# Transformer block with gated FFNs and a delta-rule plus convolution mixer

A Trainium2 kernel in Tile, and a series of changes to it. Each change is traced through the code, then its result is given.

The kernel carries 512 rows of width 1024, in four 128-row tiles, through a gated FFN, a mixer, the `w_out` projection and a second gated FFN. `wblock` loads each weight block by DMA and splits it into an F32R pair, and `mm3` sums three matmuls per product in PSUM. The mixer runs convolution channels beside a chunked delta-rule recurrence: `prep`, `scores` and `solve` build the operands for each pair of head blocks, and `chain` walks eight chunks and hands each half to `head_out`. PSUM is one pool with tags `A` and `B` of four slots each, and a single `ht` slot passes from `ht` to `ht2`, `mix` and `ht3`. Tile generates the semaphores and the waits for slots from the reads and writes of each tile.

## The inputs

The reference program's inputs, by name, type and shape:

~~~text
x: float32 [1, 512, 1024]
ffn1_norm_pre: float32 [1, 1024]
ffn1_norm_post: float32 [1, 1024]
ffn1_w_gu: float32 [1, 1024, 5632]
ffn1_w_down: float32 [1, 2816, 1024]
mix_norm_pre: float32 [1, 1024]
mix_norm_post: float32 [1, 1024]
w_in: float32 [1, 1024, 2816]
shift_mu: float32 [1, 1792]
w_up: float32 [1, 64, 512]
w0: float32 [1, 512]
a_up: float32 [1, 64, 512]
a0: float32 [1, 512]
g_up: float32 [1, 128, 512]
k_k: float32 [1, 512]
k_a: float32 [1, 512]
r_k: float32 [1, 8, 64]
gn_w: float32 [1, 512]
gn_b: float32 [1, 512]
conv_dw: float32 [1, 31, 512]
conv_b: float32 [1, 512]
conv_ln_w: float32 [1, 512]
conv_ln_b: float32 [1, 512]
w_out: float32 [1, 1024, 1024]
ffn2_norm_pre: float32 [1, 1024]
ffn2_norm_post: float32 [1, 1024]
ffn2_w_gu: float32 [1, 1024, 5632]
ffn2_w_down: float32 [1, 2816, 1024]
~~~

## The kernel

This version passes the check below.

~~~python
import math
from contextlib import ExitStack, contextmanager
import concourse.bass as bass
from concourse import mybir
from concourse.masks import make_identity
from concourse._compat import with_exitstack
F32 = mybir.dt.float32
F32R = mybir.dt.float32r
I32 = mybir.dt.int32
BF16 = mybir.dt.bfloat16
AF = mybir.ActivationFunctionType
ALU = mybir.AluOpType
AX = mybir.AxisListType
PSUM = bass.MemoryType.PSUM
DRAM = bass.MemoryType.DRAM
P = 128
D = 1024
SEQ = 512
NT = SEQ // P
KD = D // P
DFF = 2816
NF = DFF // P
RMS_EPS = 1e-6
class Ctx:
    pass
def rsqrt_small(c, v, tag, scale=1.0):
    nc = c.nc
    n = v.shape[-1]
    p = v.shape[0]
    y = c.sm.tile([P, n], F32, name="rs_y", tag=f"rsy{n}", bufs=4)[:p]
    w = c.sm.tile([P, n], F32, name="rs_w", tag=f"rsw{n}", bufs=4)[:p]
    nc.vector.tensor_scalar(y.bitcast(I32), v.bitcast(I32), -0.5, float(0x5F3759DF), ALU.mult, ALU.add)
    for i in range(3):
        if n == 1:
            nc.vector.scalar_tensor_tensor(w, y, v, y, ALU.mult, ALU.mult)
        else:
            nc.vector.tensor_tensor(w, y, y, ALU.mult)
            nc.vector.tensor_tensor(w, w, v, ALU.mult)
        s = scale if i == 2 else 1.0
        nc.vector.tensor_scalar(w, w, -0.5 * s, 1.5 * s, ALU.mult, ALU.add)
        nc.vector.tensor_tensor(y, y, w, ALU.mult)
    return y
def wblock(c, i, hi=None, lo=None):
    nc = c.nc
    raw = c.wp.tile([P, 1024], F32, name="wraw", tag="raw", bufs=c.nraw)
    nc.sync.dma_start(raw, c.A["w"][i])
    if hi is None:
        hi = c.wp.tile([P, 1024], F32R, name="whi", tag="hi", bufs=c.nhl)
        lo = c.wp.tile([P, 1024], F32R, name="wlo", tag="lo", bufs=c.nhl)
    nc.scalar.copy(hi, raw)
    nc.vector.tensor_tensor(lo, raw, hi, ALU.subtract)
    return hi, lo
def mm3(nc, out, lh, ll, rh, rl, start, stop):
    nc.tensor.matmul(out, lhsT=lh, rhs=rh, start=start, stop=False)
    nc.tensor.matmul(out, lhsT=ll, rhs=rh, start=False, stop=False)
    nc.tensor.matmul(out, lhsT=lh, rhs=rl, start=False, stop=stop)
def row_ms(c, parts, n, eps):
    nc = c.nc
    s = c.sm.tile([P, len(parts)], F32, name="ms_s", tag=f"mss{len(parts)}", bufs=4)
    for i, a in enumerate(parts):
        j = c.sm.tile([P, 1024], BF16, name="ms_j", tag="msj", bufs=1)
        nc.scalar.activation(j[:, : a.shape[-1]], a, AF.Square, accum_out=s[:, i : i + 1])
    v = c.sm.tile([P, 1], F32, name="ms_v", tag="msv", bufs=4)
    if len(parts) == 2:
        nc.vector.tensor_tensor(v, s[:, 0:1], s[:, 1:2], ALU.add)
        nc.vector.tensor_scalar(v, v, 1.0 / n, eps, ALU.mult, ALU.add)
    else:
        nc.vector.tensor_scalar(v, s, 1.0 / n, eps, ALU.mult, ALU.add)
    return v
def pre_norm(c, t, x, gpre, ht):
    nc = c.nc
    v = row_ms(c, [x], D, RMS_EPS)
    y = rsqrt_small(c, v, "pre")
    xn = c.qp.tile([P, D], F32, name="xn", tag="q4")
    nc.gpsimd.tensor_tensor(xn, x, gpre, ALU.mult)
    nc.vector.tensor_scalar(xn, xn, y, None, ALU.mult)
    for h in range(2):
        pt = c.pp.tile([P, 4, P], F32, name="pt", tag="B")
        for k in range(4):
            kk = h * 4 + k
            nc.tensor.transpose(out=pt[:, k], in_=xn[:, kk * P : (kk + 1) * P], identity=c.ident)
        hi = ht[:, 0, h * 4 : h * 4 + 4, t * P : (t + 1) * P]
        lo = ht[:, 1, h * 4 : h * 4 + 4, t * P : (t + 1) * P]
        nc.scalar.copy(hi, pt)
        nc.vector.tensor_tensor(lo, pt, hi, ALU.subtract)
def post_norm(c, t, ps, gpost, scale, xin, xout):
    nc = c.nc
    v = row_ms(c, ps, D, RMS_EPS)
    fg = c.qp.tile([P, D], F32, name="fg", tag="q4")
    for h in range(2):
        nc.vector.tensor_tensor(fg[:, h * 512 : h * 512 + 512], ps[h], gpost[:, h * 512 : h * 512 + 512], ALU.mult)
    y = rsqrt_small(c, v, "post", scale)
    nc.vector.scalar_tensor_tensor(xout, fg, y, xin, ALU.mult, ALU.add)
def gain(c, i):
    g = c.qp.tile([P, D], F32, name="gain", tag="q4")
    c.nc.scalar.dma_start(g, c.A["gains"][i : i + 1, :].broadcast_to([P, D]))
    return g
def ffn(c, wbase, ht, finish):
    nc = c.nc
    gp = c.gp
    if True:
        gs = []
        def tail(f, psg, psu):
            sg = gp.tile([P, 512], F32, name="sg", tag="sg", bufs=2)
            nc.scalar.activation(sg, psg, AF.Silu)
            nc.vector.tensor_tensor(sg, sg, psu, ALU.mult)
            g = gp.tile([P, 2, 512], F32R, name="g", tag="g", bufs=NF)
            nc.scalar.copy(g[:, 0], sg)
            nc.vector.tensor_tensor(g[:, 1], sg, g[:, 0], ALU.subtract)
            gs.append(g)
        LA = 2
        pend = []
        def load(f):
            pend.append((wblock(c, wbase + 2 * f), wblock(c, wbase + 2 * f + 1)))
        for f in range(1):
            load(f)
        for f in range(NF):
            if f + 1 < NF:
                load(f + 1)
            w = pend[f]
            pss = [c.pp.tile([P, 512], F32, name="psgu", tag="A") for _ in range(2)]
            spans = [(0, 512)] if f >= 2 else [(0, 256), (256, 512)]
            for a, b in spans:
                for j in range(2):
                    wh, wl = w[j]
                    for k in range(KD):
                        mm3(nc, pss[j][:, a:b], wh[:, k * P : k * P + P], wl[:, k * P : k * P + P],
                            ht[:, 0, k, a:b], ht[:, 1, k, a:b], k == 0, k == KD - 1)
            tail(f, *pss)
        wd = wbase + 2 * NF
        acc = [[None] * NT, [None] * NT]
        NS = 8
        for half in range(2):
            for t in range(NT):
                acc[half][t] = c.pp.tile([P, 512], F32, name="psd", tag="BA"[half])
            nb = NF // 2 if half == 0 else (NF - NS) // 2
            for kb in range(nb):
                wh, wl = wblock(c, wd + half * (NF // 2) + kb)
                for kk in range(2):
                    k = kb * 2 + kk
                    for t in range(NT):
                        mm3(nc, acc[half][t], gs[k][:, 0, t * P : t * P + P], gs[k][:, 1, t * P : t * P + P],
                            wh[:, kk * 512 : kk * 512 + 512], wl[:, kk * 512 : kk * 512 + 512],
                            k == 0, k == NF - 1)
        last = []
        for kb in range((NF - NS) // 2, NF // 2):
            hi = gp.tile([P, 1024], F32R, name="lhi", tag="g", bufs=NF)
            lo = gp.tile([P, 1024], F32R, name="llo", tag="g", bufs=NF)
            last.append(wblock(c, wd + NF // 2 + kb, hi, lo))
        for t in range(NT):
            for kb in range(NS // 2):
                wh, wl = last[kb]
                for kk in range(2):
                    k = NF - NS + kb * 2 + kk
                    mm3(nc, acc[1][t], gs[k][:, 0, t * P : t * P + P], gs[k][:, 1, t * P : t * P + P],
                        wh[:, kk * 512 : kk * 512 + 512], wl[:, kk * 512 : kk * 512 + 512],
                        False, k == NF - 1)
            finish(t, [acc[0][t], acc[1][t]])
def shift(c, ps, mu, omu, dst):
    nc = c.nc
    nc.scalar.mul(dst, ps, omu)
    nc.vector.scalar_tensor_tensor(dst[:, 1:], ps[:, : SEQ - 1], mu, dst[:, 1:], ALU.mult, ALU.add)
class Mixer:
    HALF_SCALE = 0.5 * math.exp(-0.5)
    def __init__(self, c, ht, wbase, pool):
        self.c, self.ht, self.wbase, self.mp = c, ht, wbase, pool
        self.nblk = 0
        self.setup()
    def t(self, shape, name, bufs=1, tag=None, dt=F32):
        return self.mp.tile(shape, dt, name=name, tag=tag or name, bufs=bufs)
    def ps(self, shape, tag):
        return self.c.pp.tile(shape, F32, name="mps", tag=tag)
    @contextmanager
    def later(self, n):
        tc = self.c.tc
        p = tc.cur_priority
        tc.cur_priority = p + n
        yield
        tc.cur_priority = p + 1
    def setup(self):
        c, nc = self.c, self.c.nc
        V = self.t([P, 178], "vecs")
        nc.sync.dma_start(V, c.A["vecs"])
        self.V = V
        names = ["mu_r", "mu_k", "mu_v", "w0", "a0", "k_k", "k_a", "r_k", "gn_w", "gn_b", "conv_b", "ln_w", "ln_b"]
        self.v = {n: V[:, 4 * i : 4 * i + 4] for i, n in enumerate(names)}
        self.v["mu_wa"], self.v["mu_g"] = V[:, 52:53], V[:, 53:54]
        X = self.t([P, 160], "vecx")
        dw = V[:, 54:178]
        self.dw = X[:, 36:160]
        nc.vector.tensor_scalar(self.dw, dw, 0.5, None, ALU.mult)
        v = self.v
        nc.vector.tensor_scalar(X[:, 0:12], V[:, 0:12], -1.0, 1.0, ALU.mult, ALU.add)
        nc.vector.tensor_scalar(X[:, 12:14], V[:, 52:54], -1.0, 1.0, ALU.mult, ALU.add)
        v["o_r"], v["o_k"], v["o_v"], v["o_wa"], v["o_g"] = X[:, 0:4], X[:, 4:8], X[:, 8:12], X[:, 12:13], X[:, 13:14]
        nc.vector.tensor_scalar(X[:, 16:32], V[:, 12:28], 0.5, None, ALU.mult)
        v["w0h"], v["a0h"], v["kkh"], v["kah"] = X[:, 16:20], X[:, 20:24], X[:, 24:28], X[:, 28:32]
        nc.vector.tensor_scalar(X[:, 32:36], X[:, 28:32], -1.0, 1.0, ALU.mult, ALU.add)
        v["ka1"] = X[:, 32:36]
        self.wup = self.t([P, 512], "wup")
        nc.sync.dma_start(self.wup, c.A["wa_up"])
        self.gup = self.t([P, 512], "gup")
        nc.sync.dma_start(self.gup, c.A["g_up"])
        bo = self.t([P, P], "blkones")
        nc.gpsimd.memset(bo, 0.0)
        nc.gpsimd.memset(bo[0:64, 0:64], 1.0)
        nc.gpsimd.memset(bo[64:128, 64:128], 1.0)
        self.bo = bo
        self.ind = bo[:, 0:128:64]
        I2 = self.t([P, 64], "I2")
        nc.vector.tensor_copy(I2[0:64], c.ident[0:64, 0:64])
        nc.vector.tensor_copy(I2[64:128], c.ident[64:128, 64:128])
        self.I2 = I2
        self.cen = self.t([P, 64], "cen")
        nc.vector.tensor_scalar(self.cen, I2, -1.0 / 64, None, ALU.add)
        z = self.t([P, 64], "z64")
        nc.gpsimd.memset(z, 0.0)
        self.maskI = self.t([P, 64], "maskI")
        nc.vector.tensor_tensor_scan(self.maskI, z, I2, 0.0, ALU.add, ALU.add)
        self.maskS = self.t([P, 64], "maskS")
        nc.vector.tensor_tensor(self.maskS, self.maskI, I2, ALU.subtract)
        self.sm = self.t([P, 8, 65], "scanmask", dt=BF16)
        nc.gpsimd.memset(self.sm, 1.0)
        nc.gpsimd.memset(self.sm[:, :, 0:1], 0.0)
        self.mdram = [c.dp.tile([64, 32, 32], F32, name="md") for _ in range(2)]
        self.rdram = [c.dp.tile([64, 32, 32], F32, name="rd") for _ in range(2)]
        self.tdram = [c.dp.tile([64, 32, 32], F32, name="td") for _ in range(2)]
        self.ndram = [c.dp.tile([64, 32], F32, name="nd") for _ in range(2)]
        self.ZR = [self.t([P, 2, 8, 3, 64], "ZR", 2) for _ in range(2)]
        self.L3A, self.L3B, self.SV, self.Rt, self.Mt = ([None, None] for _ in range(5))
        self.LC = [self.t([P, 2, 8], "LC", 2) for _ in range(2)]
        self.BV = [None] * 4
        self.bk = [None] * 4
        self.acc = [None] * 4
    def proj(self, split=False):
        c, nc, ht = self.c, self.c.nc, self.ht
        wh, wl = wblock(c, self.wbase + self.nblk)
        self.nblk += 1
        ps = self.ps([P, SEQ], "A")
        for a, b in [(0, 256), (256, 512)] if split else [(0, 512)]:
            for k in range(KD):
                mm3(nc, ps[:, a:b], wh[:, k * P : k * P + P], wl[:, k * P : k * P + P],
                    ht[:, 0, k, a:b], ht[:, 1, k, a:b], k == 0, k == KD - 1)
        return ps
    def conv(self, ct, split, vec):
        c, nc, v = self.c, self.c.nc, self.v
        pv = self.proj(split)
        pg = self.proj(split)
        th = self.t([P, SEQ], "cpr", 2)
        nc.scalar.activation(th, pg, AF.Tanh, scale=0.5)
        gp = self.t([P, SEQ + 30], "gpad", 4)
        nc.gpsimd.memset(gp[:, 0:30], 0.0)
        nc.vector.scalar_tensor_tensor(gp[:, 30:], th, 1.0, pv, ALU.add, ALU.mult)
        acc = self.t([P, SEQ], "cacc", 4)
        self.acc[ct] = acc
        dw = self.dw[:, ct * 31 : ct * 31 + 31]
        with self.later(c.conv_later):
            if vec:
                nc.vector.tensor_scalar(acc, gp[:, 0:SEQ], dw[:, 0:1], v["conv_b"][:, ct : ct + 1], ALU.mult, ALU.add)
                for j in range(1, 31):
                    nc.vector.scalar_tensor_tensor(acc, gp[:, j : j + SEQ], dw[:, j : j + 1], acc, ALU.mult, ALU.add)
            else:
                nc.scalar.activation(acc, gp[:, 0:SEQ], AF.Identity, scale=dw[:, 0:1], bias=v["conv_b"][:, ct : ct + 1])
                for j in range(1, 31):
                    pr = self.t([P, SEQ], "cpr", 2)
                    nc.scalar.mul(pr, gp[:, j : j + SEQ], dw[:, j : j + 1])
                    nc.gpsimd.tensor_tensor(acc, acc, pr, ALU.add)
    def lora_in(self):
        c, nc, v = self.c, self.c.nc, self.v
        ps = self.proj()
        self.wa = self.t([P, SEQ], "wa")
        shift(c, ps, v["mu_wa"], v["o_wa"], self.wa)
        nc.scalar.activation(self.wa[0:64], self.wa[0:64], AF.Tanh)
    def lora_g(self):
        c, nc, v = self.c, self.c.nc, self.v
        ps = self.proj()
        self.sg = self.t([P, SEQ], "wa")
        shift(c, ps, v["mu_g"], v["o_g"], self.sg)
        nc.scalar.activation(self.sg, self.sg, AF.Tanh, scale=0.5)
        nc.vector.tensor_scalar(self.sg, self.sg, 0.5, 0.5, ALU.mult, ALU.add)
    def prep(self, hp):
        c, nc, v = self.c, self.c.nc, self.v
        G, l = hp // 2, hp % 2
        h1 = slice(hp, hp + 1)
        ch = lambda a: a.rearrange("p (c i) -> p c i", c=8)
        if l == 0:
            self.SV[G] = self.t([P, 2, 2, 8, 64], "SV", c.ng)
        ZR, SV = self.ZR[G], self.SV[G]
        psk = self.proj()
        k = self.t([P, SEQ], "k")
        shift(c, psk, v["mu_k"][:, h1], v["o_k"][:, h1], k)
        pw = self.ps([P, SEQ], "B")
        nc.tensor.matmul(pw, lhsT=self.wup[0:64, hp * P : hp * P + P], rhs=self.wa[0:64], start=True, stop=True)
        pa = self.ps([P, SEQ], "B")
        nc.tensor.matmul(pa, lhsT=self.wup[64:128, hp * P : hp * P + P], rhs=self.wa[64:128], start=True, stop=True)
        u = self.t([P, 8, 65], "u")
        nc.gpsimd.memset(u[:, :, 0:1], 0.0)
        nc.scalar.activation(u[:, :, 1:], ch(pw), AF.Tanh, scale=0.5, bias=v["w0h"][:, h1])
        nc.vector.tensor_scalar(u[:, :, 1:], u[:, :, 1:], 1.0, None, ALU.add)
        fl = lambda a: a.rearrange("p c i -> p (c i)")
        L = u
        nc.vector.tensor_tensor_scan(fl(L), fl(self.sm), fl(u), 0.0, ALU.mult, ALU.add)
        lam = self.t([P, 8, 65], "lam")
        nc.scalar.activation(lam, L, AF.Exp, scale=-self.HALF_SCALE)
        nc.scalar.activation(L[:, :, 1:], L[:, :, 1:], AF.Exp, scale=self.HALF_SCALE)
        iL = L[:, :, 1:]
        nc.gpsimd.tensor_copy(self.LC[G][:, l], lam[:, :, 64])
        ta = self.t([P, SEQ], "ta")
        nc.scalar.activation(ta, pa, AF.Tanh, scale=0.5, bias=v["a0h"][:, h1])
        kka = self.t([P, SEQ], "tk", 2)
        nc.vector.scalar_tensor_tensor(kka, ta, 1.0, k, ALU.add, ALU.mult)
        bk = self.t([P, 8, 3, 64], "bk", c.nbk)
        self.bk[hp] = bk
        for r, s in ((slice(0, 64), 0), (slice(64, 128), 2)):
            nc.vector.scalar_tensor_tensor(bk[r, :, s, :], ch(kka)[r], v["kkh"][r, h1], iL[r], ALU.mult, ALU.mult)
        nc.scalar.activation(ta, ta, AF.Identity, scale=v["kah"][:, h1], bias=v["ka1"][:, h1])
        nc.vector.tensor_tensor(ta, ta, k, ALU.mult)
        nc.vector.tensor_tensor(bk[:, :, 1, :], ch(ta), iL, ALU.mult)
        for r, s in ((slice(0, 64), 0), (slice(64, 128), 2)):
            nc.vector.scalar_tensor_tensor(ZR[r, l, :, s, :], ch(k)[r], v["k_k"][r, h1], lam[r, :, 0:64], ALU.mult, ALU.mult)
        sq = self.t([P, SEQ], "tk", 2)
        nc.scalar.activation(sq, k, AF.Square, scale=v["k_k"][:, h1])
        pn = self.ps([2, SEQ], "B")
        nc.tensor.matmul(pn, lhsT=self.ind, rhs=sq, start=True, stop=True)
        n2 = sq[0:2]
        nc.scalar.copy(n2, pn)
        nc.sync.dma_start(self.ndram[G][l * 32 : l * 32 + 32, :].rearrange("(h s) i -> h s i", h=2),
                          n2.rearrange("h (s i) -> h s i", i=32))
        psr = self.proj()
        r_ = self.t([P, SEQ], "tk", 2)
        shift(c, psr, v["mu_r"][:, h1], v["o_r"][:, h1], r_)
        nc.vector.tensor_tensor(ZR[:, l, :, 1, :], ch(r_), lam[:, :, 1:], ALU.mult)
        nc.vector.scalar_tensor_tensor(r_, r_, v["r_k"][:, h1], ta, ALU.mult, ALU.mult)
        psv = self.proj()
        vt = self.t([P, SEQ], "v", 4)
        self.BV[hp] = vt
        shift(c, psv, v["mu_v"][:, h1], v["o_v"][:, h1], vt)
        self.scores(hp)
        pv = self.ps([P, 8, 64], "B")
        for cc in range(8):
            s = slice(cc * 64, cc * 64 + 64)
            nc.tensor.matmul(pv[64:128, cc], lhsT=vt[0:64, s], rhs=self.cen[0:64], start=True, stop=True)
            nc.tensor.matmul(pv[0:64, cc], lhsT=vt[64:128, s], rhs=self.cen[64:128], start=True, stop=True)
        nc.scalar.copy(SV[64:128, l, 0], pv[64:128])
        nc.scalar.copy(SV[0:64, l, 1], pv[0:64])
        pb = self.ps([P, SEQ], "B")
        nc.tensor.matmul(pb, lhsT=self.bo, rhs=r_, start=True, stop=True)
        nc.vector.tensor_tensor(vt, vt, pb, ALU.mult)
    def scores(self, hp):
        c, nc = self.c, self.c.nc
        G, l = hp // 2, hp % 2
        if l == 0:
            self.L3A[G] = self.t([P, 2, 2, 8, 64], "L3A", c.ng)
            self.L3B[G] = self.t([P, 2, 2, 8, 64], "L3B", c.ng)
            self.Mt[G] = self.t([P, 2, 8, 64], "Mt", c.ng)
        ZR, bk, L3A, L3B, Mt = self.ZR[G], self.bk[hp], self.L3A[G], self.L3B[G], self.Mt[G]
        lo, hi = slice(0, 64), slice(64, 128)
        bc = lambda m: m.unsqueeze(1).broadcast_to([m.shape[0], 4, 64])
        for par in range(2):
            g, o = (lo, hi) if par == 0 else (hi, lo)
            s2 = slice(par, par + 2)
            za = slice(0, 64) if par == 0 else slice(64, 128)
            ra = slice(64, 128) if par == 0 else slice(0, 64)
            for c0 in (0, 4):
                ps = self.ps([P, 4, P], "B")
                for cc in range(4):
                    nc.tensor.matmul(ps[:, cc], lhsT=bk[g, c0 + cc, s2].rearrange("p a b -> p (a b)"),
                                     rhs=ZR[g, l, c0 + cc, s2].rearrange("p a b -> p (a b)"), start=True, stop=True)
                cs = slice(c0, c0 + 4)
                nc.scalar.copy(Mt[g, l, cs], ps[g, :, za])
                nc.vector.tensor_tensor(L3A[:, l, par, cs], ps[:, :, ra], bc(self.maskI), ALU.mult)
                nc.vector.tensor_tensor(ZR[o, l, cs, 2 * par, :], ps[o, :, za], bc(self.maskS[o]), ALU.mult)
            pt = self.ps([P, 8, 64], "B")
            for cc in range(8):
                nc.tensor.transpose(out=pt[:, cc], in_=bk[g, cc, s2].rearrange("p a b -> p (a b)"),
                                    identity=c.ident[g, g])
            nc.scalar.copy(L3B[:, l, par], pt)
    def solve(self, G):
        c, nc = self.c, self.c.nc
        Mt = self.Mt[G]
        md = self.mdram[G].rearrange("(l g c f) j i -> l g c f j i", l=2, g=2, c=8)
        for par in range(2):
            for f in range(2):
                r0 = par * 64 + f * 32
                for l in range(2):
                    nc.sync.dma_start(md[l, par, :, f].rearrange("c j i -> j c i"), Mt[r0 : r0 + 32, l, :, f * 32 : f * 32 + 32])
        N = self.t([64, 32, 32], "N")
        nc.sync.dma_start(N, self.mdram[G])
        D = self.t([64, 3, 32], "D")
        nc.sync.dma_start(D[:, 0], self.ndram[G])
        nc.vector.tensor_scalar(D[:, 0], D[:, 0], 1e-12, None, ALU.max)
        nc.vector.reciprocal(D[:, 1], D[:, 0])
        nc.vector.tensor_scalar(D[:, 2], D[:, 1], -1.0, None, ALU.mult)
        T = self.t([64, 32, 32], "T")
        nc.gpsimd.memset(T, 0.0)
        nc.gpsimd.memset(T.rearrange("p i k -> p (i k)")[:, ::33], 1.0)
        nc.vector.tensor_tensor(N, N, D[:, 1:2, :].broadcast_to([64, 32, 32]), ALU.mult)
        tmp = self.t([64, 256], "stmp")
        for j in range(31):
            m, n = 31 - j, j + 1
            w = tmp[:, : m * n].rearrange("p (a b) -> p a b", b=n)
            nc.vector.tensor_tensor(w, N[:, j, j + 1 :].unsqueeze(2).broadcast_to([64, m, n]),
                                    T[:, j : j + 1, :n].broadcast_to([64, m, n]), ALU.mult)
            nc.vector.tensor_tensor(T[:, j + 1 :, :n], T[:, j + 1 :, :n], w, ALU.subtract)
        nc.vector.tensor_tensor(N, T.rearrange("p i k -> p k i"), D[:, 2].unsqueeze(2).broadcast_to([64, 32, 32]), ALU.mult)
        nc.vector.tensor_tensor(T, T, D[:, 2:3, :].broadcast_to([64, 32, 32]), ALU.mult)
        nc.sync.dma_start(self.rdram[G], N)
        nc.sync.dma_start(self.tdram[G], T)
        Rt = Mt
        self.Rt[G] = Rt
        T1 = self.t([P, 2, 8, 32], "cpr", 2)
        rd = self.rdram[G].rearrange("(l g c f) j i -> l g c f j i", l=2, g=2, c=8)
        td = self.tdram[G].rearrange("(l g c f) j i -> l g c f j i", l=2, g=2, c=8)
        for par in range(2):
            nc.gpsimd.memset(Rt[par * 64 + 32 : par * 64 + 64, :, :, 0:32], 0.0)
            for l in range(2):
                nc.sync.dma_start(T1[par * 64 : par * 64 + 32, l], td[l, par, :, 0].rearrange("c j i -> j c i"))
                for f in range(2):
                    r0 = par * 64 + f * 32
                    nc.sync.dma_start(Rt[r0 : r0 + 32, l, :, f * 32 : f * 32 + 32], rd[l, par, :, f].rearrange("c j i -> j c i"))
        pP = self.ps([P, 2, 8, 32], "B")
        P1 = self.t([P, 2, 8, 32], "cpr", 2)
        pR = self.ps([P, 2, 8, 32], "B")
        up = [slice(0, 32), slice(64, 96)]
        dn = [slice(32, 64), slice(96, 128)]
        for l in range(2):
            for cc in range(8):
                for par in range(2):
                    nc.tensor.matmul(pP[dn[par], l, cc], lhsT=Mt[up[par], l, cc, 32:64], rhs=T1[up[par], l, cc], start=True, stop=True)
        for par in range(2):
            nc.scalar.copy(P1[dn[par]], pP[dn[par]])
        for l in range(2):
            for cc in range(8):
                for par in range(2):
                    nc.tensor.matmul(pR[up[par], l, cc], lhsT=P1[dn[par], l, cc], rhs=Rt[dn[par], l, cc, 32:64], start=True, stop=True)
        for par in range(2):
            nc.scalar.copy(Rt[up[par], :, :, 32:64], pR[up[par]])
    def chain(self, G, mix):
        c, nc = self.c, self.c.nc
        ZR, SV, L3A, L3B, Rt, LC, I2 = self.ZR[G], self.SV[G], self.L3A[G], self.L3B[G], self.Rt[G], self.LC[G], self.I2
        lo, hi = slice(0, 64), slice(64, 128)
        gr, ot = (lo, hi), (hi, lo)
        for par in range(2):
            nc.gpsimd.memset(SV[gr[par], :, par, 0, :], 0.0)
        Yb = None
        for cc in range(8):
            if cc % 4 == 0:
                Yb = self.t([P, 4, 2, 64], "gpad", 4)
            pc = self.ps([P, 3, 2, 64], "A")
            pd = self.ps([P, 2, 64], "A")
            lp = [(l, par) for l in range(2) for par in range(2)]
            for l, par in lp:
                nc.tensor.matmul(pc[gr[par], 2, l], lhsT=I2[gr[par]], rhs=SV[gr[par], l, par, cc],
                                 start=l == 0, stop=False, skip_group_check=True)
            for l, par in lp:
                nc.tensor.matmul(pc[gr[par], 0, l], lhsT=ZR[:, l, cc, 2 * par], rhs=SV[:, l, par, cc],
                                 start=False, stop=True, skip_group_check=True)
            Xs = self.t([P, 2, 64], "Xs", 2)
            nc.scalar.copy(Xs, pc[:, 0])
            for l, par in lp:
                nc.tensor.matmul(pd[ot[par], l], lhsT=ZR[gr[par], l, cc, 1], rhs=SV[gr[par], l, par, cc],
                                 start=l == 0, stop=False, skip_group_check=True)
            for l, par in lp:
                nc.tensor.matmul(pc[gr[par], 1, l], lhsT=Rt[gr[par], l, cc], rhs=Xs[gr[par], l],
                                 start=False, stop=True, skip_group_check=True)
            nc.scalar.copy(SV[lo, :, 0, cc], pc[lo, 1])
            nc.vector.tensor_copy(SV[hi, :, 1, cc], pc[hi, 1])
            for l, par in lp:
                nc.tensor.matmul(pc[gr[par], 2, l], lhsT=L3B[:, l, par, cc], rhs=SV[:, l, par, cc],
                                 start=False, stop=True, skip_group_check=True)
            for l, par in lp:
                nc.tensor.matmul(pd[ot[par], l], lhsT=L3A[:, l, par, cc], rhs=SV[:, l, par, cc],
                                 start=False, stop=True, skip_group_check=True)
            if cc < 7:
                for par in range(2):
                    nc.vector.tensor_tensor(SV[gr[par], :, par, cc + 1], pc[gr[par], 2],
                                            LC[gr[par], :, cc].unsqueeze(2).broadcast_to([64, 2, 64]), ALU.mult)
            nc.scalar.copy(Yb[:, cc % 4], pd)
            if cc % 4 == 3:
                self.head_out(G, cc // 4, Yb, mix)
    def head_out(self, G, q, Yb, mix):
        c, nc, v = self.c, self.c.nc, self.v
        lo, hi = slice(0, 64), slice(64, 128)
        gr, ot = (lo, hi), (hi, lo)
        y2 = self.ps([P, 8, 64], "A")
        yv = Yb.rearrange("p c l n -> p (c l) n")
        nc.scalar.activation(y2, yv, AF.Square)
        s = c.sm.tile([P, 8], F32, name="gs", tag="gs", bufs=2)
        nc.vector.tensor_reduce(s, y2, AX.X, ALU.add)
        nc.vector.tensor_scalar(s, s, 1.0 / 64, 64e-5, ALU.mult, ALU.add)
        y = rsqrt_small(c, s, "gn")
        nc.vector.tensor_tensor(yv, yv, y.unsqueeze(2).broadcast_to([P, 8, 64]), ALU.mult)
        ts = slice(q * 256, q * 256 + 256)
        for l in range(2):
            hp = G * 2 + l
            pz = self.ps([P, 2, 256], "A")
            for cc in range(4):
                for par in range(2):
                    nc.tensor.matmul(pz[gr[par], 0, cc * 64 : cc * 64 + 64], lhsT=Yb[ot[par], cc, l], rhs=self.I2[ot[par]], start=True, stop=True)
            nc.tensor.matmul(pz[:, 1], lhsT=self.gup[:, hp * P : hp * P + P], rhs=self.sg[:, ts], start=True, stop=True)
            o = self.t([P, 256], "gpad", 4)
            nc.vector.scalar_tensor_tensor(o, pz[:, 0], v["gn_w"][:, hp : hp + 1], self.BV[hp][:, ts], ALU.mult, ALU.add)
            nc.vector.scalar_tensor_tensor(o, o, v["gn_b"][:, hp : hp + 1], pz[:, 1], ALU.add, ALU.mult)
            nc.scalar.copy(mix[:, 0, hp, ts], o)
            nc.vector.tensor_tensor(mix[:, 1, hp, ts], o, mix[:, 0, hp, ts], ALU.subtract)
    def conv_out(self, mix):
        c, nc, v = self.c, self.c.nc, self.v
        for tp in range(2):
            pbs = [self.ps([P, 2, 256], "B") for _ in range(2)]
            for ti in range(2):
                t = tp * 2 + ti
                pc = self.ps([P, 4, P], "B")
                for ct in range(4):
                    nc.tensor.transpose(out=pc[:, ct], in_=self.acc[ct][:, t * P : t * P + P], identity=c.ident)
                st = c.sm.tile([P, 6], F32, name="bst", tag="bst", bufs=2)
                nc.vector.bn_stats(st, pc.rearrange("p a b -> p (a b)"))
                mv = c.sm.tile([P, 2], F32, name="bmv", tag="bmv", bufs=2)
                nc.vector.bn_aggr(mv, st)
                va = c.sm.tile([P, 1], F32, name="lva", tag="lva", bufs=2)
                nc.vector.tensor_scalar(va, mv[:, 1:2], 1e-5, None, ALU.add)
                y = rsqrt_small(c, va, "ln")
                nm = c.sm.tile([P, 1], F32, name="lnm", tag="lnm", bufs=2)
                nc.vector.scalar_tensor_tensor(nm, mv[:, 0:1], -1.0, y, ALU.mult, ALU.mult)
                cn = self.t([P, 4, P], "gpad", 4)
                nc.scalar.activation(cn, pc, AF.Identity, scale=y, bias=nm)
                for ct in range(4):
                    nc.tensor.transpose(out=pbs[ct // 2][:, ct % 2, ti * P : ti * P + P], in_=cn[:, ct], identity=c.ident)
            for ct in range(4):
                o = self.t([P, 256], "gpad", 4)
                ts = slice(tp * 256, tp * 256 + 256)
                nc.scalar.activation(o, pbs[ct // 2][:, ct % 2], AF.Silu, scale=v["ln_w"][:, ct : ct + 1], bias=v["ln_b"][:, ct : ct + 1])
                nc.scalar.copy(mix[:, 0, 4 + ct, ts], o)
                nc.vector.tensor_tensor(mix[:, 1, 4 + ct, ts], o, mix[:, 0, 4 + ct, ts], ALU.subtract)
def w_out(c, wbase, mix, finish):
    nc = c.nc
    acc = [[None] * NT, [None] * NT]
    def step(half, t, w, kb, first, last):
        wh, wl = w
        for kk in range(2):
            k = kb * 2 + kk
            mm3(nc, acc[half][t], mix[:, 0, k, t * P : t * P + P], mix[:, 1, k, t * P : t * P + P],
                wh[:, kk * 512 : kk * 512 + 512], wl[:, kk * 512 : kk * 512 + 512],
                first and kk == 0, last and kk == 1)
    order = [2, 3, 0, 1]
    for t in range(NT):
        acc[0][t] = c.pp.tile([P, 512], F32, name="pso", tag="B")
    for n, kb in enumerate(order):
        w = wblock(c, wbase + kb)
        for t in range(NT):
            step(0, t, w, kb, n == 0, n == 3)
    ws = []
    for kb in order:
        hi = c.gp.tile([P, 1024], F32R, name="lhi", tag="g", bufs=NF)
        lo = c.gp.tile([P, 1024], F32R, name="llo", tag="g", bufs=NF)
        ws.append(wblock(c, wbase + 4 + kb, hi, lo))
    for t in range(NT):
        acc[1][t] = c.pp.tile([P, 512], F32, name="pso", tag="A")
        for n, kb in enumerate(order):
            step(1, t, ws[n], kb, n == 0, n == 3)
        finish(t, [acc[0][t], acc[1][t]])
NB_FFN = 2 * NF + NF
NB_IN = 22
NB_OUT = 8
@with_exitstack
def body(es, tc, A, O, first=True, mixer=True, second=True):
    nc = tc.nc
    c = Ctx()
    c.tc, c.nc, c.A = tc, nc, A
    c.nraw, c.nhl = 2, 2
    c.conv_later = 600
    c.nbk, c.ng = 1, 2
    cp = es.enter_context(tc.tile_pool(name="const", bufs=1))
    c.sm = es.enter_context(tc.tile_pool(name="small", bufs=2))
    c.wp = es.enter_context(tc.tile_pool(name="w", bufs=3))
    hp = es.enter_context(tc.tile_pool(name="ht", bufs=1))
    c.pp = es.enter_context(tc.tile_pool(name="ps", bufs=4, space=PSUM))
    c.dp = es.enter_context(tc.tile_pool(name="dram", bufs=1, space=DRAM))
    c.ident = cp.tile([P, P], F32, name="ident")
    make_identity(nc, c.ident)
    xs = c.dp.tile([SEQ, D], F32, name="xs")
    def new_ht():
        return hp.tile([P, 2, KD, SEQ], F32R, name="hT", tag="ht")
    def phase():
        s = ExitStack()
        c.qp = s.enter_context(tc.tile_pool(name="q", bufs=8, reuse_waits="tile"))
        c.gp = s.enter_context(tc.tile_pool(name="g", bufs=1, reuse_waits="tile"))
        return s
    with phase():
        x = []
        g = gain(c, 0)
        for t in range(NT):
            xt = c.qp.tile([P, D], F32, name="x", tag="q4")
            nc.sync.dma_start(xt, A["x"][t * P : t * P + P, :])
            x.append(xt)
        ht = new_ht()
        for t in range(NT):
            pre_norm(c, t, x[t], g, ht)
        gpo, gpr = gain(c, 1), gain(c, 2)
        ht2 = []
        def fin(t, ps):
            if not ht2:
                ht2.append(new_ht())
            post_norm(c, t, ps, gpo, 0.5, x[t], x[t])
            nc.sync.dma_start(xs[t * P : t * P + P, :], x[t])
            pre_norm(c, t, x[t], gpr, ht2[0])
        ffn(c, 0, ht, fin)
    ht = ht2[0]
    with tc.tile_pool(name="mix", bufs=1, reuse_waits="tile") as mp:
        m = Mixer(c, ht, NB_FFN, mp)
        for ct in range(4):
            m.conv(ct, ct < 1, ct < 2)
        m.lora_in()
        m.prep(0)
        m.prep(1)
        m.solve(0)
        m.prep(2)
        m.prep(3)
        m.solve(1)
        m.lora_g()
        mix = new_ht()
        m.chain(0, mix)
        m.conv_out(mix)
        m.chain(1, mix)
    with phase():
        x2 = []
        gpo, gpr = gain(c, 3), gain(c, 4)
        ht3 = []
        def fin(t, ps):
            if not ht3:
                ht3.append(new_ht())
            xi = c.qp.tile([P, D], F32, name="x", tag="q4")
            nc.sync.dma_start(xi, xs[t * P : t * P + P, :])
            x2.append(xi)
            post_norm(c, t, ps, gpo, 1.0, xi, xi)
            pre_norm(c, t, xi, gpr, ht3[0])
        w_out(c, NB_FFN + NB_IN, mix, fin)
        gpo2 = gain(c, 5)
        def fin2(t, ps):
            post_norm(c, t, ps, gpo2, 0.5, x2[t], x2[t])
            nc.sync.dma_start(O["out"][t * P : t * P + P, :], x2[t])
        ffn(c, NB_FFN + NB_IN + NB_OUT, ht3[0], fin2)
def _blocks_cols(w, order):
    n = w.shape[1] // P
    t = w.reshape(KD, P, n, P).transpose(2, 1, 0, 3).reshape(n, P, KD * P)
    return t[order]
def _blocks_rows(w):
    k = w.shape[0]
    return w.reshape(k // 256, 2, P, 2, 512).transpose(3, 0, 2, 1, 4).reshape(k // P, P, 1024)
def host_layout(inputs):
    import numpy as np
    a = {k: np.asarray(v) for k, v in inputs.items()}
    gu = [f + s * NF for f in range(NF) for s in range(2)]
    win = [14, 18, 15, 19, 16, 20, 17, 21, 12] + [b for hp in range(4) for b in (4 + hp, hp, 8 + hp)] + [13]
    w = np.concatenate([
        _blocks_cols(a["ffn1_w_gu"][0], gu), _blocks_rows(a["ffn1_w_down"][0]),
        _blocks_cols(a["w_in"][0], win), _blocks_rows(a["w_out"][0]),
        _blocks_cols(a["ffn2_w_gu"][0], gu), _blocks_rows(a["ffn2_w_down"][0])])
    gains = np.concatenate([a[n] for n in ("ffn1_norm_pre", "ffn1_norm_post", "mix_norm_pre", "mix_norm_post",
                                           "ffn2_norm_pre", "ffn2_norm_post")])
    mu = a["shift_mu"][0]
    col = lambda v: v.reshape(4, P).T
    vecs = np.concatenate(
        [col(mu[0:512]), col(mu[512:1024]), col(mu[1024:1536])]
        + [col(a[n][0].reshape(512)) for n in ("w0", "a0", "k_k", "k_a", "r_k", "gn_w", "gn_b", "conv_b", "conv_ln_w", "conv_ln_b")]
        + [mu[1536:1664].reshape(P, 1), mu[1664:1792].reshape(P, 1)]
        + [a["conv_dw"][0].reshape(31, 4, P).transpose(2, 1, 0).reshape(P, 124)], axis=1)
    return {
        "x": np.ascontiguousarray(a["x"][0]), "w": np.ascontiguousarray(w), "gains": np.ascontiguousarray(gains),
        "vecs": np.ascontiguousarray(vecs),
        "wa_up": np.ascontiguousarray(np.concatenate([a["w_up"][0], a["a_up"][0]])),
        "g_up": np.ascontiguousarray(a["g_up"][0]),
    }
def kernel(**inputs):
    import concourse.bacc as _bacc
    import concourse.tile as _tile
    from concourse.bass_utils import run_bass_kernel_spmd as _run
    nc = _bacc.Bacc("TRN2", target_bir_lowering=False, num_devices=1)
    arrays = host_layout(inputs)
    A = {k: nc.dram_tensor(k, v.shape, mybir.dt.from_np(v.dtype), kind="ExternalInput").ap() for k, v in arrays.items()}
    O = {"out": nc.dram_tensor("out", (SEQ, D), F32, kind="ExternalOutput").ap()}
    with _tile.TileContext(nc) as tc:
        body(tc, A, O)
    r = _run(nc, [arrays], core_ids=[0])
    return r.results[0]["out"].reshape(1, SEQ, D)
~~~

## The check

Each version is built for the chip and then run in the instruction-level simulator with its race detector on. The run must end, and the outputs must be finite and agree with the reference within bounds. A version can fail by a data race (a PSUM bank conflict among them), a semaphore race, a deadlock, NaN or inf, wrong values, a read of memory that it has not written, or a refusal by the build. The simulator fills memory that was never written with NaN and refuses most reads of bytes that still belong to an earlier tile. Tile gives a tile its slot at its first write; tiles of one tag take their slots in the order in which the code first writes them, while other ready work may be reordered; a deadlock over slots is found when the kernel is built.

## Change 1, to the kernel above

~~~diff
--- before.py
+++ after.py
@@ -274,7 +274,7 @@
     def lora_g(self):
         c, nc, v = self.c, self.c.nc, self.v
         ps = self.proj()
-        self.sg = self.t([P, SEQ], "wa")
+        self.sg = self.t([P, SEQ], "sg_l")
         shift(c, ps, v["mu_g"], v["o_g"], self.sg)
         nc.scalar.activation(self.sg, self.sg, AF.Tanh, scale=0.5)
         nc.vector.tensor_scalar(self.sg, self.sg, 0.5, 0.5, ALU.mult, ALU.add)
@@ -446,36 +446,34 @@
         for cc in range(8):
             if cc % 4 == 0:
                 Yb = self.t([P, 4, 2, 64], "gpad", 4)
-            pc = self.ps([P, 3, 2, 64], "A")
-            pd = self.ps([P, 2, 64], "A")
+            pc = self.ps([P, 2, 2, 64], "A")
+            pd = self.ps([P, 2, 2, 64], "A")
             lp = [(l, par) for l in range(2) for par in range(2)]
             for l, par in lp:
-                nc.tensor.matmul(pc[gr[par], 2, l], lhsT=I2[gr[par]], rhs=SV[gr[par], l, par, cc],
-                                 start=l == 0, stop=False, skip_group_check=True)
-            for l, par in lp:
-                nc.tensor.matmul(pc[gr[par], 0, l], lhsT=ZR[:, l, cc, 2 * par], rhs=SV[:, l, par, cc],
-                                 start=False, stop=True, skip_group_check=True)
+                nc.tensor.matmul(pc[gr[par], 0, l], lhsT=ZR[:, l, cc, 2 * par], rhs=SV[:, l, par, cc], start=True, stop=True)
             Xs = self.t([P, 2, 64], "Xs", 2)
             nc.scalar.copy(Xs, pc[:, 0])
             for l, par in lp:
-                nc.tensor.matmul(pd[ot[par], l], lhsT=ZR[gr[par], l, cc, 1], rhs=SV[gr[par], l, par, cc],
+                nc.tensor.matmul(pd[ot[par], 1, l], lhsT=ZR[gr[par], l, cc, 1], rhs=SV[gr[par], l, par, cc],
                                  start=l == 0, stop=False, skip_group_check=True)
             for l, par in lp:
-                nc.tensor.matmul(pc[gr[par], 1, l], lhsT=Rt[gr[par], l, cc], rhs=Xs[gr[par], l],
-                                 start=False, stop=True, skip_group_check=True)
+                nc.tensor.matmul(pd[gr[par], 0, l], lhsT=I2[gr[par]], rhs=SV[gr[par], l, par, cc],
+                                 start=False, stop=False, skip_group_check=True)
+            for l, par in lp:
+                nc.tensor.matmul(pc[gr[par], 1, l], lhsT=Rt[gr[par], l, cc], rhs=Xs[gr[par], l], start=True, stop=True)
             nc.scalar.copy(SV[lo, :, 0, cc], pc[lo, 1])
             nc.vector.tensor_copy(SV[hi, :, 1, cc], pc[hi, 1])
             for l, par in lp:
-                nc.tensor.matmul(pc[gr[par], 2, l], lhsT=L3B[:, l, par, cc], rhs=SV[:, l, par, cc],
+                nc.tensor.matmul(pd[gr[par], 0, l], lhsT=L3B[:, l, par, cc], rhs=SV[:, l, par, cc],
                                  start=False, stop=True, skip_group_check=True)
             for l, par in lp:
-                nc.tensor.matmul(pd[ot[par], l], lhsT=L3A[:, l, par, cc], rhs=SV[:, l, par, cc],
+                nc.tensor.matmul(pd[ot[par], 1, l], lhsT=L3A[:, l, par, cc], rhs=SV[:, l, par, cc],
                                  start=False, stop=True, skip_group_check=True)
             if cc < 7:
                 for par in range(2):
-                    nc.vector.tensor_tensor(SV[gr[par], :, par, cc + 1], pc[gr[par], 2],
+                    nc.vector.tensor_tensor(SV[gr[par], :, par, cc + 1], pd[gr[par], 0],
                                             LC[gr[par], :, cc].unsqueeze(2).broadcast_to([64, 2, 64]), ALU.mult)
-            nc.scalar.copy(Yb[:, cc % 4], pd)
+            nc.scalar.copy(Yb[:, cc % 4], pd[:, 1])
             if cc % 4 == 3:
                 self.head_out(G, cc // 4, Yb, mix)
     def head_out(self, G, q, Yb, mix):
@@ -490,17 +488,21 @@
         nc.vector.tensor_scalar(s, s, 1.0 / 64, 64e-5, ALU.mult, ALU.add)
         y = rsqrt_small(c, s, "gn")
         nc.vector.tensor_tensor(yv, yv, y.unsqueeze(2).broadcast_to([P, 8, 64]), ALU.mult)
+        pz = self.ps([P, 2, 256], "A")
+        for l in range(2):
+            for cc in range(4):
+                for par in range(2):
+                    nc.tensor.matmul(pz[gr[par], l, cc * 64 : cc * 64 + 64], lhsT=Yb[ot[par], cc, l], rhs=self.I2[ot[par]], start=True, stop=True)
+        pg = self.ps([P, 2, 256], "A")
         ts = slice(q * 256, q * 256 + 256)
         for l in range(2):
             hp = G * 2 + l
-            pz = self.ps([P, 2, 256], "A")
-            for cc in range(4):
-                for par in range(2):
-                    nc.tensor.matmul(pz[gr[par], 0, cc * 64 : cc * 64 + 64], lhsT=Yb[ot[par], cc, l], rhs=self.I2[ot[par]], start=True, stop=True)
-            nc.tensor.matmul(pz[:, 1], lhsT=self.gup[:, hp * P : hp * P + P], rhs=self.sg[:, ts], start=True, stop=True)
+            nc.tensor.matmul(pg[:, l], lhsT=self.gup[:, hp * P : hp * P + P], rhs=self.sg[:, ts], start=True, stop=True)
+        for l in range(2):
+            hp = G * 2 + l
             o = self.t([P, 256], "gpad", 4)
-            nc.vector.scalar_tensor_tensor(o, pz[:, 0], v["gn_w"][:, hp : hp + 1], self.BV[hp][:, ts], ALU.mult, ALU.add)
-            nc.vector.scalar_tensor_tensor(o, o, v["gn_b"][:, hp : hp + 1], pz[:, 1], ALU.add, ALU.mult)
+            nc.vector.scalar_tensor_tensor(o, pz[:, l], v["gn_w"][:, hp : hp + 1], self.BV[hp][:, ts], ALU.mult, ALU.add)
+            nc.vector.scalar_tensor_tensor(o, o, v["gn_b"][:, hp : hp + 1], pg[:, l], ALU.add, ALU.mult)
             nc.scalar.copy(mix[:, 0, hp, ts], o)
             nc.vector.tensor_tensor(mix[:, 1, hp, ts], o, mix[:, 0, hp, ts], ALU.subtract)
     def conv_out(self, mix):
@@ -568,7 +570,7 @@
     c.tc, c.nc, c.A = tc, nc, A
     c.nraw, c.nhl = 2, 2
     c.conv_later = 600
-    c.nbk, c.ng = 1, 2
+    c.nbk, c.ng = 1, 1
     cp = es.enter_context(tc.tile_pool(name="const", bufs=1))
     c.sm = es.enter_context(tc.tile_pool(name="small", bufs=2))
     c.wp = es.enter_context(tc.tile_pool(name="w", bufs=3))
~~~

The change gives `self.sg` its own tag, sets `c.ng` to 1, moves the state accumulation in `chain` from `pc` into `pd`, and batches the `pz` and `pg` matmuls in `head_out`. Two things are to be checked: whether each `start` flag in `pd` clears only bits that no open group still needs, and whether `chain(0)` can release `SV`, `L3A`, `L3B` and `Mt` while `prep(2)` waits for them.

In `pd`, the `ZR` matmuls into `pd[ot[par], 1, l]` come first, and `start=l == 0` clears the bank's bits once for partitions 64-127 and once for 0-63. No `I2` group is open yet, so the later writes to `pd[gr[par], 0, l]` find clear bits and overwrite. The flags hold. Beside constants and parameters, `chain(0)` reads only group 0's tiles and `self.sg`, which now has its own slot. The stalled `scores` of `prep(2)` fills tag `B`, and `psr` of `prep(3)` keeps one `A` slot, so three remain for `pc` and `pd`. That place holds too.

The row tiles decide. The last `ZR` matmul, l = 1 and par = 1, takes operands from partitions 64-127 and writes partitions 0-63 of `pd`. The next instruction, the first `I2` matmul, takes operands from partitions 0-63 and writes the same partitions of the same bank. Only PE queue order lies between them. The Trainium skill's page "PSUM — Partial Sum Buffer" states that TensorE writes from different row tiles of one tiling mode into one bank and quadrant collide, so this is a race on the chip as well.

Verdict: it fails with a data race.

Result: the version failed with a data race.

~~~text
PsumBankConflict: PSUM bank conflict (core 0): PE WRITE(mps_4607) and the earlier PE WRITE(mps_4607) both use PSUM bank 6, partitions 0-31, and nothing orders them: the earlier instruction is PE instruction #2503 and engine PE is only synchronized with PE instructions through #2499. PSUM collision: two Tensor Engine matmuls from different row tiles (stationary operands at SBUF partitions 64 and 0, tiling mode 64x64) write the same PSUM bank quadrant (partitions 0-63 and 0-63) without ordering. The PE array runs different row tiles of one tiling mode concurrently; on trn2 this is NRT error 1004 (PSUM_COLLISION) at 4 or more fp32 columns per matmul and silently wrong sums at 1-2 columns. Order the two with a semaphore wait, or put them on different banks. (neuron-cc's scheduler fences such pairs, in a pass concourse does not run; Tile serializes the accesses to each PSUM bank.)
[cut]
~~~

## Change 2, to the kernel above

~~~diff
--- before.py
+++ after.py
@@ -177,6 +177,13 @@
         tc.cur_priority = p + n
         yield
         tc.cur_priority = p + 1
+    @contextmanager
+    def at(self, p):
+        tc = self.c.tc
+        q = tc.cur_priority
+        tc.cur_priority = p
+        yield
+        tc.cur_priority = q
     def setup(self):
         c, nc = self.c, self.c.nc
         V = self.t([P, 178], "vecs")
@@ -289,9 +296,9 @@
         psk = self.proj()
         k = self.t([P, SEQ], "k")
         shift(c, psk, v["mu_k"][:, h1], v["o_k"][:, h1], k)
-        pw = self.ps([P, SEQ], "B")
+        pw = self.ps([P, SEQ], "A")
         nc.tensor.matmul(pw, lhsT=self.wup[0:64, hp * P : hp * P + P], rhs=self.wa[0:64], start=True, stop=True)
-        pa = self.ps([P, SEQ], "B")
+        pa = self.ps([P, SEQ], "A")
         nc.tensor.matmul(pa, lhsT=self.wup[64:128, hp * P : hp * P + P], rhs=self.wa[64:128], start=True, stop=True)
         u = self.t([P, 8, 65], "u")
         nc.gpsimd.memset(u[:, :, 0:1], 0.0)
@@ -320,7 +327,7 @@
             nc.vector.scalar_tensor_tensor(ZR[r, l, :, s, :], ch(k)[r], v["k_k"][r, h1], lam[r, :, 0:64], ALU.mult, ALU.mult)
         sq = self.t([P, SEQ], "tk", 2)
         nc.scalar.activation(sq, k, AF.Square, scale=v["k_k"][:, h1])
-        pn = self.ps([2, SEQ], "B")
+        pn = self.ps([2, SEQ], "A")
         nc.tensor.matmul(pn, lhsT=self.ind, rhs=sq, start=True, stop=True)
         n2 = sq[0:2]
         nc.scalar.copy(n2, pn)
@@ -336,14 +343,14 @@
         self.BV[hp] = vt
         shift(c, psv, v["mu_v"][:, h1], v["o_v"][:, h1], vt)
         self.scores(hp)
-        pv = self.ps([P, 8, 64], "B")
+        pv = self.ps([P, 8, 64], "A")
         for cc in range(8):
             s = slice(cc * 64, cc * 64 + 64)
             nc.tensor.matmul(pv[64:128, cc], lhsT=vt[0:64, s], rhs=self.cen[0:64], start=True, stop=True)
             nc.tensor.matmul(pv[0:64, cc], lhsT=vt[64:128, s], rhs=self.cen[64:128], start=True, stop=True)
         nc.scalar.copy(SV[64:128, l, 0], pv[64:128])
         nc.scalar.copy(SV[0:64, l, 1], pv[0:64])
-        pb = self.ps([P, SEQ], "B")
+        pb = self.ps([P, SEQ], "A")
         nc.tensor.matmul(pb, lhsT=self.bo, rhs=r_, start=True, stop=True)
         nc.vector.tensor_tensor(vt, vt, pb, ALU.mult)
     def scores(self, hp):
@@ -362,7 +369,7 @@
             za = slice(0, 64) if par == 0 else slice(64, 128)
             ra = slice(64, 128) if par == 0 else slice(0, 64)
             for c0 in (0, 4):
-                ps = self.ps([P, 4, P], "B")
+                ps = self.ps([P, 4, P], "A")
                 for cc in range(4):
                     nc.tensor.matmul(ps[:, cc], lhsT=bk[g, c0 + cc, s2].rearrange("p a b -> p (a b)"),
                                      rhs=ZR[g, l, c0 + cc, s2].rearrange("p a b -> p (a b)"), start=True, stop=True)
@@ -370,7 +377,7 @@
                 nc.scalar.copy(Mt[g, l, cs], ps[g, :, za])
                 nc.vector.tensor_tensor(L3A[:, l, par, cs], ps[:, :, ra], bc(self.maskI), ALU.mult)
                 nc.vector.tensor_tensor(ZR[o, l, cs, 2 * par, :], ps[o, :, za], bc(self.maskS[o]), ALU.mult)
-            pt = self.ps([P, 8, 64], "B")
+            pt = self.ps([P, 8, 64], "A")
             for cc in range(8):
                 nc.tensor.transpose(out=pt[:, cc], in_=bk[g, cc, s2].rearrange("p a b -> p (a b)"),
                                     identity=c.ident[g, g])
@@ -418,6 +425,11 @@
                 for f in range(2):
                     r0 = par * 64 + f * 32
                     nc.sync.dma_start(Rt[r0 : r0 + 32, l, :, f * 32 : f * 32 + 32], rd[l, par, :, f].rearrange("c j i -> j c i"))
+        self.T1 = T1
+    def solve_b(self, G):
+        c, nc = self.c, self.c.nc
+        Mt = Rt = self.Mt[G]
+        T1 = self.T1
         pP = self.ps([P, 2, 8, 32], "B")
         P1 = self.t([P, 2, 8, 32], "cpr", 2)
         pR = self.ps([P, 2, 8, 32], "B")
@@ -446,8 +458,8 @@
         for cc in range(8):
             if cc % 4 == 0:
                 Yb = self.t([P, 4, 2, 64], "gpad", 4)
-            pc = self.ps([P, 3, 2, 64], "A")
-            pd = self.ps([P, 2, 64], "A")
+            pc = self.ps([P, 3, 2, 64], "B")
+            pd = self.ps([P, 2, 64], "B")
             lp = [(l, par) for l in range(2) for par in range(2)]
             for l, par in lp:
                 nc.tensor.matmul(pc[gr[par], 2, l], lhsT=I2[gr[par]], rhs=SV[gr[par], l, par, cc],
@@ -482,7 +494,7 @@
         c, nc, v = self.c, self.c.nc, self.v
         lo, hi = slice(0, 64), slice(64, 128)
         gr, ot = (lo, hi), (hi, lo)
-        y2 = self.ps([P, 8, 64], "A")
+        y2 = self.ps([P, 8, 64], "B")
         yv = Yb.rearrange("p c l n -> p (c l) n")
         nc.scalar.activation(y2, yv, AF.Square)
         s = c.sm.tile([P, 8], F32, name="gs", tag="gs", bufs=2)
@@ -493,7 +505,7 @@
         ts = slice(q * 256, q * 256 + 256)
         for l in range(2):
             hp = G * 2 + l
-            pz = self.ps([P, 2, 256], "A")
+            pz = self.ps([P, 2, 256], "B")
             for cc in range(4):
                 for par in range(2):
                     nc.tensor.matmul(pz[gr[par], 0, cc * 64 : cc * 64 + 64], lhsT=Yb[ot[par], cc, l], rhs=self.I2[ot[par]], start=True, stop=True)
@@ -543,7 +555,7 @@
                 first and kk == 0, last and kk == 1)
     order = [2, 3, 0, 1]
     for t in range(NT):
-        acc[0][t] = c.pp.tile([P, 512], F32, name="pso", tag="B")
+        acc[0][t] = c.pp.tile([P, 512], F32, name="pso", tag="A")
     for n, kb in enumerate(order):
         w = wblock(c, wbase + kb)
         for t in range(NT):
@@ -554,7 +566,7 @@
         lo = c.gp.tile([P, 1024], F32R, name="llo", tag="g", bufs=NF)
         ws.append(wblock(c, wbase + 4 + kb, hi, lo))
     for t in range(NT):
-        acc[1][t] = c.pp.tile([P, 512], F32, name="pso", tag="A")
+        acc[1][t] = c.pp.tile([P, 512], F32, name="pso", tag="B")
         for n, kb in enumerate(order):
             step(1, t, ws[n], kb, n == 0, n == 3)
         finish(t, [acc[0][t], acc[1][t]])
@@ -613,14 +625,20 @@
         m.prep(0)
         m.prep(1)
         m.solve(0)
+        p0 = tc.cur_priority
         m.prep(2)
         m.prep(3)
+        mix = new_ht()
+        p1 = tc.cur_priority
         m.solve(1)
         m.lora_g()
-        mix = new_ht()
-        m.chain(0, mix)
+        with m.at(p0):
+            m.solve_b(0)
+            m.chain(0, mix)
+        with m.at(p1):
+            m.solve_b(1)
+            m.chain(1, mix)
         m.conv_out(mix)
-        m.chain(1, mix)
     with phase():
         x2 = []
         gpo, gpr = gain(c, 3), gain(c, 4)
~~~

The change swaps many PSUM tags between `A` and `B`, splits the end of `solve` into `solve_b`, and issues `solve_b` and `chain` at earlier priorities through `at`. Two things are to be checked: whether `self.T1` in each `solve_b(G)` call is the tile that `solve(G)` loaded, and whether `chain(0)` can first write `mix` in the `ht` slot without a cycle of waits.

`solve(0)` sets `self.T1`, `solve(1)` sets it again, and only then does `solve_b(0)` execute `T1 = self.T1`. Group 0's `pP` is therefore formed from group 1's tile, a wrong operand. Slot waits are settled when the kernel is built, before any value exists, so a deadlock is met first. `mix` is first written in `head_out`, once 22 projections have read `ht2`. With `c.ng` at 2, none of them waits for `chain(0)`, so that place holds.

`mix` then owns the single `ht` slot in `w_out`. First writes to tag `B` run `acc[1][0]`, two `pt` for t = 0, `acc[1][1]`, two `pt` for t = 1, `acc[1][2]`. `post_norm` releases the first two accumulators, so the four `pt` tiles hold 4 of 4 slots. Each waits for `nc.scalar.copy(hi, pt)`, which writes `ht3[0]` and needs the `ht` slot. `mix` keeps that slot until the steps for t = 2 and t = 3 have read it. Those for t = 2 need `acc[1][2]`, which needs a `B` slot. The circle is closed.

Verdict: it deadlocks.

Result: the version deadlocked.

~~~text
DeadlockException: Deadlock detected!
Tile whi_6015 (needed by I-6017, InstTensorCopy from kernel.py::50) is waiting for a slot of tag 'hi' of pool 'w' (bufs=2); all of that tag's slots are held by whi_6003, whi_6009.
Tile wraw_6129 (needed by I-6130, InstDMACopy from kernel.py::46) is waiting for a slot of tag 'raw' of pool 'w' (bufs=2); all of that tag's slots are held by wraw_6013, wraw_6019.
Tile hT_5683 (needed by I-5735, InstTensorCopy from kernel.py::84) is waiting for a slot of tag 'ht' of pool 'ht' (bufs=1); all of that tag's slots are held by hT_4323.
Tile pso_5829 (needed by I-5830, InstMatmult from kernel.py::54) is waiting for a slot of tag 'B' of pool 'ps' (bufs=4); all of that tag's slots are held by pt_5730, pt_5737, pt_5815, pt_5822.
[cut]
~~~

## Change 3, to the kernel above

~~~diff
--- before.py
+++ after.py
@@ -71,7 +71,7 @@
     nc = c.nc
     v = row_ms(c, [x], D, RMS_EPS)
     y = rsqrt_small(c, v, "pre")
-    xn = c.qp.tile([P, D], F32, name="xn", tag="q4")
+    xn = c.gp.tile([P, D], F32, name="xn", tag="g", bufs=NF)
     nc.gpsimd.tensor_tensor(xn, x, gpre, ALU.mult)
     nc.vector.tensor_scalar(xn, xn, y, None, ALU.mult)
     for h in range(2):
@@ -86,7 +86,7 @@
 def post_norm(c, t, ps, gpost, scale, xin, xout):
     nc = c.nc
     v = row_ms(c, ps, D, RMS_EPS)
-    fg = c.qp.tile([P, D], F32, name="fg", tag="q4")
+    fg = c.gp.tile([P, D], F32, name="fg", tag="g", bufs=NF)
     for h in range(2):
         nc.vector.tensor_tensor(fg[:, h * 512 : h * 512 + 512], ps[h], gpost[:, h * 512 : h * 512 + 512], ALU.mult)
     y = rsqrt_small(c, v, "post", scale)
@@ -177,6 +177,13 @@
         tc.cur_priority = p + n
         yield
         tc.cur_priority = p + 1
+    @contextmanager
+    def at(self, p):
+        tc = self.c.tc
+        q = tc.cur_priority
+        tc.cur_priority = p
+        yield
+        tc.cur_priority = q
     def setup(self):
         c, nc = self.c, self.c.nc
         V = self.t([P, 178], "vecs")
@@ -289,9 +296,9 @@
         psk = self.proj()
         k = self.t([P, SEQ], "k")
         shift(c, psk, v["mu_k"][:, h1], v["o_k"][:, h1], k)
-        pw = self.ps([P, SEQ], "B")
+        pw = self.ps([P, SEQ], "A")
         nc.tensor.matmul(pw, lhsT=self.wup[0:64, hp * P : hp * P + P], rhs=self.wa[0:64], start=True, stop=True)
-        pa = self.ps([P, SEQ], "B")
+        pa = self.ps([P, SEQ], "A")
         nc.tensor.matmul(pa, lhsT=self.wup[64:128, hp * P : hp * P + P], rhs=self.wa[64:128], start=True, stop=True)
         u = self.t([P, 8, 65], "u")
         nc.gpsimd.memset(u[:, :, 0:1], 0.0)
@@ -320,7 +327,7 @@
             nc.vector.scalar_tensor_tensor(ZR[r, l, :, s, :], ch(k)[r], v["k_k"][r, h1], lam[r, :, 0:64], ALU.mult, ALU.mult)
         sq = self.t([P, SEQ], "tk", 2)
         nc.scalar.activation(sq, k, AF.Square, scale=v["k_k"][:, h1])
-        pn = self.ps([2, SEQ], "B")
+        pn = self.ps([2, SEQ], "A")
         nc.tensor.matmul(pn, lhsT=self.ind, rhs=sq, start=True, stop=True)
         n2 = sq[0:2]
         nc.scalar.copy(n2, pn)
@@ -336,14 +343,14 @@
         self.BV[hp] = vt
         shift(c, psv, v["mu_v"][:, h1], v["o_v"][:, h1], vt)
         self.scores(hp)
-        pv = self.ps([P, 8, 64], "B")
+        pv = self.ps([P, 8, 64], "A")
         for cc in range(8):
             s = slice(cc * 64, cc * 64 + 64)
             nc.tensor.matmul(pv[64:128, cc], lhsT=vt[0:64, s], rhs=self.cen[0:64], start=True, stop=True)
             nc.tensor.matmul(pv[0:64, cc], lhsT=vt[64:128, s], rhs=self.cen[64:128], start=True, stop=True)
         nc.scalar.copy(SV[64:128, l, 0], pv[64:128])
         nc.scalar.copy(SV[0:64, l, 1], pv[0:64])
-        pb = self.ps([P, SEQ], "B")
+        pb = self.ps([P, SEQ], "A")
         nc.tensor.matmul(pb, lhsT=self.bo, rhs=r_, start=True, stop=True)
         nc.vector.tensor_tensor(vt, vt, pb, ALU.mult)
     def scores(self, hp):
@@ -362,7 +369,7 @@
             za = slice(0, 64) if par == 0 else slice(64, 128)
             ra = slice(64, 128) if par == 0 else slice(0, 64)
             for c0 in (0, 4):
-                ps = self.ps([P, 4, P], "B")
+                ps = self.ps([P, 4, P], "A")
                 for cc in range(4):
                     nc.tensor.matmul(ps[:, cc], lhsT=bk[g, c0 + cc, s2].rearrange("p a b -> p (a b)"),
                                      rhs=ZR[g, l, c0 + cc, s2].rearrange("p a b -> p (a b)"), start=True, stop=True)
@@ -446,8 +453,8 @@
         for cc in range(8):
             if cc % 4 == 0:
                 Yb = self.t([P, 4, 2, 64], "gpad", 4)
-            pc = self.ps([P, 3, 2, 64], "A")
-            pd = self.ps([P, 2, 64], "A")
+            pc = self.ps([P, 3, 2, 64], "B")
+            pd = self.ps([P, 2, 64], "B")
             lp = [(l, par) for l in range(2) for par in range(2)]
             for l, par in lp:
                 nc.tensor.matmul(pc[gr[par], 2, l], lhsT=I2[gr[par]], rhs=SV[gr[par], l, par, cc],
@@ -482,7 +489,7 @@
         c, nc, v = self.c, self.c.nc, self.v
         lo, hi = slice(0, 64), slice(64, 128)
         gr, ot = (lo, hi), (hi, lo)
-        y2 = self.ps([P, 8, 64], "A")
+        y2 = self.ps([P, 8, 64], "B")
         yv = Yb.rearrange("p c l n -> p (c l) n")
         nc.scalar.activation(y2, yv, AF.Square)
         s = c.sm.tile([P, 8], F32, name="gs", tag="gs", bufs=2)
@@ -554,7 +561,7 @@
         lo = c.gp.tile([P, 1024], F32R, name="llo", tag="g", bufs=NF)
         ws.append(wblock(c, wbase + 4 + kb, hi, lo))
     for t in range(NT):
-        acc[1][t] = c.pp.tile([P, 512], F32, name="pso", tag="A")
+        acc[1][t] = c.pp.tile([P, 512], F32, name="pso", tag="B")
         for n, kb in enumerate(order):
             step(1, t, ws[n], kb, n == 0, n == 3)
         finish(t, [acc[0][t], acc[1][t]])
@@ -582,7 +589,7 @@
         return hp.tile([P, 2, KD, SEQ], F32R, name="hT", tag="ht")
     def phase():
         s = ExitStack()
-        c.qp = s.enter_context(tc.tile_pool(name="q", bufs=8, reuse_waits="tile"))
+        c.qp = s.enter_context(tc.tile_pool(name="q", bufs=6, reuse_waits="tile"))
         c.gp = s.enter_context(tc.tile_pool(name="g", bufs=1, reuse_waits="tile"))
         return s
     with phase():
~~~

The change moves `xn` and `fg` to tag `g`, cuts the `q` pool to six buffers, retags several PSUM tiles, including `acc[1][t]` of `w_out`, and adds an uncalled `at`. Two things are to be checked: whether tag `g` has slots for `fg` and `xn` beside the live `gs` and `last` tiles, and whether tag `B` has a slot for `acc[1][t]` beside the four `acc[0]` tiles.

Tag `g` has 22 slots. In `ffn`, the first seven blocks of the second half finish `gs[0]` to `gs[13]`. Of those 14 slots `last` takes eight, leaving six for `fg` and `xn`, which each `finish` frees again. In `w_out`, eight weight tiles leave 14 for four `fg` and four `xn`. The first place holds.

In `w_out`, `acc[0][0]` to `acc[0][3]` take all four `B` slots. `acc[0][0]` is read by its `Square` and `fg`'s first half, so its slot passes to `acc[1][0]`. After `post_norm` for t = 0, that slot goes to the first `pt`; `acc[0][1]`, read the same way, gives its slot to the second `pt`. Now `B` holds `acc[0][2]`, `acc[0][3]` and two `pt`, and `acc[1][1]` waits. The `pt` tiles wait for `nc.scalar.copy(hi, pt)` into `ht3[0]`, whose one `ht` slot `mix` keeps until `acc[1][1]` to `acc[1][3]` are summed. `acc[0][2]` waits for its `Square`, whose `ms_j` follows that of `acc[1][1]` in the one-slot tag `msj`. Every holder waits for `acc[1][1]`.

Verdict: it deadlocks.

Result: the version deadlocked.

~~~text
DeadlockException: Deadlock detected!
Tile gain_5999 (needed by I-6000, InstDMACopy from kernel.py::96) is waiting for a slot of tag 'q4' of pool 'q' (bufs=6); all of that tag's slots are held by gain_5506, gain_5508, x_5684, x_5769, x_5854, x_5939.
Tile whi_6015 (needed by I-6017, InstTensorCopy from kernel.py::50) is waiting for a slot of tag 'hi' of pool 'w' (bufs=2); all of that tag's slots are held by whi_6003, whi_6009.
Tile wraw_6129 (needed by I-6130, InstDMACopy from kernel.py::46) is waiting for a slot of tag 'raw' of pool 'w' (bufs=2); all of that tag's slots are held by wraw_6013, wraw_6019.
Tile hT_5683 (needed by I-5735, InstTensorCopy from kernel.py::84) is waiting for a slot of tag 'ht' of pool 'ht' (bufs=1); all of that tag's slots are held by hT_4602.
[cut]
~~~

## Change 4, to the kernel above

~~~diff
--- before.py
+++ after.py
@@ -71,7 +71,7 @@
     nc = c.nc
     v = row_ms(c, [x], D, RMS_EPS)
     y = rsqrt_small(c, v, "pre")
-    xn = c.qp.tile([P, D], F32, name="xn", tag="q4")
+    xn = c.gp.tile([P, D], F32, name="xn", tag="g", bufs=NF)
     nc.gpsimd.tensor_tensor(xn, x, gpre, ALU.mult)
     nc.vector.tensor_scalar(xn, xn, y, None, ALU.mult)
     for h in range(2):
@@ -86,7 +86,7 @@
 def post_norm(c, t, ps, gpost, scale, xin, xout):
     nc = c.nc
     v = row_ms(c, ps, D, RMS_EPS)
-    fg = c.qp.tile([P, D], F32, name="fg", tag="q4")
+    fg = c.gp.tile([P, D], F32, name="fg", tag="g", bufs=NF)
     for h in range(2):
         nc.vector.tensor_tensor(fg[:, h * 512 : h * 512 + 512], ps[h], gpost[:, h * 512 : h * 512 + 512], ALU.mult)
     y = rsqrt_small(c, v, "post", scale)
~~~

The change allocates `xn` in `pre_norm` and `fg` in `post_norm` from the `g` pool under tag `g` with `NF` slots, instead of from the `q` pool. Two things are to be checked: whether enough `gs` tiles are released before `finish` for `fg` and `xn` to get slots beside `last`, and whether the first writes of tag `g` in code order form no cycle of waits in `w_out` and `ffn`.

Tag `g` has `NF` = 22 slots of 4 KiB, the size of an `xn` or `fg` row as well. `gs` fills all 22. The second half's loop runs (22 - 8) // 2 = 7 blocks, after which `gs[0]` to `gs[13]` have no reader left, and 14 slots come free. `last` takes four `lhi` and four `llo`, so six remain. `finish` for one t needs one `fg`, freed when `xout` is written, and one `xn`, freed by its eight transposes.

The first four `xn` precede `gs` and are freed by transposes that need no `gs`. The `last` tiles follow `gs`, and their slots wait only for matmuls on `gs[0]` to `gs[13]`, whose weights sit in tags `hi` and `lo`. In `w_out`, 8 weight tiles, 4 `fg` and 4 `xn` make 16, under 22 even if none is released. There the `pt` tiles wait for the `ht` slot of `mix`, but `acc[1][0]` to `acc[1][3]` have four `A` slots, so every read of `mix` completes and `ht3` follows.

Verdict: it passes the check.

Result: the version passed the check.
